# A change to a kernel

A Trainium2 kernel in raw Bass. Each change is traced through the code before it is run; then its result is given, and at the end why.

## The inputs

From the reference program:

~~~python
D_MODEL = 1024
BATCH = 1
SEQ = 512
DEPTH = 2
F_WIDTH = D_MODEL
F_GROUP_DIM = 128
F_GROUPS = F_WIDTH // F_GROUP_DIM
RET_HEADS = 4
RET_DK = D_MODEL // RET_HEADS
RET_DV = D_MODEL // RET_HEADS
RET_QK = RET_HEADS * RET_DK
RET_V = RET_HEADS * RET_DV
CHUNK = 128
ROPE_BASE = 10000.0
DECAY_OFFSET_FWD = 0.0
DECAY_OFFSET_BWD = 0.5
D_FF = 2816
CONV_WIDTH = 3
N_MOD = 6
EPS = 1e-6
IN_SIZES = (F_WIDTH, RET_QK, RET_QK, RET_V, RET_V, D_MODEL, D_MODEL)
D_IN = F_WIDTH + 2 * RET_QK + 2 * RET_V + 2 * D_MODEL
DEPTH_2 = 1
CTX_LEN = 256
GRID_W = 64
N_MOD_2 = 9
M_HEADS = 4
M_HD = 128
M_W = M_HEADS * M_HD
CONV_W = 3
POOL_WINDOWS = (2, 4, 8, 16)
POOL_GROUPS = len(POOL_WINDOWS)
POOL_W = 512
POOL_GW = POOL_W // POOL_GROUPS
MIX_W = M_W + POOL_W
M_COLS = 3 * M_W + 4 * M_HEADS
IN_COLS = M_COLS + POOL_W
_drawn_inputs = setup_inputs
def setup_inputs(seed=0):
    out = dict(first_inputs(seed))
    for name, value in second_inputs(seed + 1).items():
        if name != "x":
            out[name + "_2"] = value
    return out
def setup_inputs(seed=0):
    import zlib
    import numpy as np
    out = dict(_drawn_inputs(seed))
    spreads = {}
    factors = {'norm1_g': 6.387,
     'norm2_g': 5.009,
     'conv_b': 5.343,
     'conv_b_2': 3.691,
     'i_bias_2': 8.0,
     'head_norm_2': 4.978}
    for name, (base, spread) in spreads.items():
        noise = np.random.default_rng([zlib.crc32(name.encode()), seed]).standard_normal(out[name].shape)
        drawn = base * np.exp(spread * noise) if base else spread * noise
        out[name] = __import__('jax').numpy.asarray(drawn.astype(out[name].dtype))
    for name, factor in factors.items():
        out[name] = (out[name] * factor).astype(out[name].dtype)
    return out
~~~

## The kernel

This version passes the check below. Parts that the changes do not touch are left out, as marked.

~~~python
from contextlib import ExitStack
import numpy as np
import concourse.bass as bass
from concourse import mybir
F32 = mybir.dt.float32
F32R = mybir.dt.float32r
ALU = mybir.AluOpType
ACT = mybir.ActivationFunctionType
S = 512
C = 256
D = 1024
DT = 8
FF = 2816
NH = 4
# ... lines 15 to 30 left out
        for half in range(2) for q in range(4)]
# ... lines 32 to 39 left out
    def __init__(self, name, sem, plan, step=1):
        self.name, self.sem, self.step, self.n = name, sem, step, 0
# ... lines 42 to 44 left out
    def up(self, *names):
        self.n += self.step
        for name in names:
            self.value[name] = self.n
        return self.step
# ... lines 50 to 55 left out
    def wait_ge(self, signal, *name):
        value = signal.at(name)
        if self.passed.get(signal.name, 0) < value:
            self.passed[signal.name] = value
            self.e.wait_ge(signal.sem, value)
class Ring:
# ... lines 62 to 66 left out
    def wait(self, lane, i):
        if self.freed[i] is not None:
            signal, was = self.freed[i]
            lane.wait_ge(signal, *was)
    def hand(self, i, signal, *freed):
        self.freed[i] = (signal, freed)
    def take(self, lane, name, signal, *freed):
        i = self.n % self.size
        self.n += 1
        self.wait(lane, i)
        before = self.freed[i]
        self.freed[i] = (signal, freed)
        self.place[name] = i, before and (before[0].name, before[1])
        return i
# ... lines 81 to 87 left out
        self.n, self.kk, self.due, self.done = 0, 0, None, set()
# ... lines 89 to 110 left out
        which, l, v, half, q = MODS[m]
# ... lines 112 to 114 left out
        for _ in range(2 if self.kk == 0 else 1):
# ... lines 116 to 131 left out
def program(nc, ws, wm, xT, cT, params, consts, sel_d, out, plan):
# ... lines 133 to 135 left out
    with ctx:
# ... lines 137 to 139 left out
        def sb(name, shape, dt=F32, stack=None):
            return (stack or ctx).enter_context(nc.sbuf_tensor(name, shape, dt))
        mm = signal("mm")
        whi, hi, ev, sq = (signal(n) for n in ("whi", "hi", "ev", "sq"))
        wlo, lo, dv, ssq, acc, modv = (signal(n) for n in ("wlo", "lo", "dv", "ssq", "acc", "modv"))
        plo, pssq, power, padd = (signal(n) for n in ("plo", "pssq", "pow", "padd"))
        landed = [signal(f"ws{i}", 16) for i in range(NS)]
        modl = [signal(f"md{i}", 16) for i in range(6)]
        par_in, idn_in, dft_in, x_in, c_in, rope_in, sel_in, mask_in, stored = (
# ... lines 149 to 152 left out
        HH = sb("HH", [128, DT, S], F32R)
        HL = sb("HL", [128, DT, S], F32R)
# ... lines 155 to 157 left out
        GLf = GL[:, :, :].rearrange("p a b -> p (a b)")
        X = sb("X", [128, DT, S])
# ... lines 160 to 166 stand in the diff
        CS = sb("CS", [128, 8])
        CS2 = sb("CS2", [128, 8, 2])
        AB = sb("AB", [128, 8])
        V4 = sb("V4", [128, 8])
        HM = sb("HM", [128, 4])
        OC = sb("OC", [128, 3])
        IDN = sb("IDN", [128, 128])
        ONE = sb("ONE", [128, 128])
        VM = sb("VM", [128, 8])
        ONR = sb("ONR", [128, 128], F32R)
# ... lines 177 to 190 left out
        DV = sb("DV", [128, 8])
# ... lines 192 to 197 left out
        PS = [ctx.enter_context(nc.psum_tensor(f"ps{i}", [128, S], F32)) for i in range(8)]
        STAT, MODP, DEN = PS[6], PS[7], PS[7]
        banks = Ring("banks", 6, plan)
# ... lines 201 to 203 left out
        sn = Ring("sn", 2, plan)
        def SA(*name):
            return SCR[:, sa.of(*name), :]
# ... lines 207 to 210 left out
        def SN(*name):
            return SCR[:, 5 + sn.of(*name), :]
# ... lines 213 to 218 left out
        def hx(k, n=S):
# ... lines 220 to 278 left out
        def tensor(e):
            pe = Lane(e)
            cur = {"n": -1, "used": 8}
            def block(*specs):
                if cur["used"] + len(specs) > 8:
                    cur["n"] += 1
                    cur["used"] = 0
                    if dry:
                        chunks.append([])
                    pe.wait_ge(wlo, "w", cur["n"])
                if dry:
                    chunks[cur["n"]].extend(specs)
                a = cur["used"] * 128
                cur["used"] += len(specs)
                b = cur["used"] * 128
                return WH[:, cur["n"] % NW, a:b], WL[:, cur["n"] % NW, a:b]
            def close():
                cur["used"] = 8
            def mm3(o, wh, wl, mh, ml, start, stop):
                e.matmul(o, wh, mh, start=start, stop=False)
                e.matmul(o, wh, ml, start=False, stop=False)
                return e.matmul(o, wl, mh, start=False, stop=stop)
            def ended(inst, *names):
                inst.then_inc(mm.sem, mm.up(*names, ("w", cur["n"])))
                for name in names:
                    upto[name] = cur["n"]
            def done(inst, *names):
                inst.then_inc(mm.sem, mm.up(*names))
                for name in names:
                    upto[name] = cur["n"]
            def take_bank(name, freed_by, *freed):
                return PS[banks.take(pe, name, freed_by, *freed)]
            def lin(name, nk, spec, mov, o, ready=None, bg=True):
                for k in range(nk):
                    if ready:
                        pe.wait_ge(lo, *ready(k))
                    wh, wl = block(spec(k))
                    inst = mm3(o, wh, wl, *mov(k), k == 0, k == nk - 1)
                    if k == nk - 1:
                        ended(inst, name)
                    elif cur["used"] == 8:
# ... lines 320 to 336 stand in the diff
                before = MODS[MODS.index((which, l, v, half, 0)) - 1][:3] if (which, l, v) != ("ada", 0, 0) else None
                if half == 0 and before:
# ... lines 339 to 346 left out
                done(inst, ("mod", which, l, v, half))
            walk = Walk(total=mod_total)
            stat = {"free": None, "sums": None}
            def stat_free():
# ... lines 351 to 380 stand in the diff
                    pe.wait_ge(lo, "dft")
                    pe.wait_ge(lo, "uf", l, g)
                    uh, ul = GHf[:, 16 * S:16 * S + 640], GLf[:, 16 * S:16 * S + 640]
                    for t in range(4):
# ... lines 385 to 388 left out
                        if t == 2:
                            mm3(o, uh[:, 512:640], ul[:, 512:640], CH[:, 0:128], CL[:, 0:128], False, True)
                    done(inst, ("cd", l, g))
# ... lines 392 to 398 stand in the diff
                        lin(("u", l, g), 8, lambda k: ("w_in", l, k * 128, g * 128), hx, p[:, :])
                    if g:
# ... lines 401 to 433 left out
                def part_b(h, first=None, second=None):
                    close()
                    v = [take_bank(("v", l, h, t), lo, "v", l, h, t) for t in range(4)]
                    for k in range(8):
                        wh, wl = block(*[("w_in", l, k * 128, (24 + 2 * h + c) * 128) for c in range(2)])
                        for t in range(4):
                            mh, ml = HH[:, k, t * 128:t * 128 + 128], HL[:, k, t * 128:t * 128 + 128]
# ... lines 441 to 462 left out
                def part_d(h):
                    pe.wait_ge(lo, "v", l, h, 3)
                    for t in range(2):
                        p = take_bank(("y", l, h, t), dv, "y", l, h, t)
                        for jt in range(4):
                            a = (jt % 2) * 256 + t * 128
                            pe.wait_ge(plo, "s", l, h, jt)
                            inst = mm3(p[:, :], GH[:, 4 + jt // 2, a:a + 128], GL[:, 4 + jt // 2, a:a + 128],
# ... lines 471 to 477 stand in the diff
                part_b(0)
                part_c(0)
# ... lines 480 to 498 left out
                    p = take_bank(("o", l, n), dv, "x", "o", l, n)
                    lin(("o", l, n), 8, lambda k: ("w_out", l, k * 128, n * 128), slot, p[:, :], lambda k: ("mg", l, k))
# ... lines 501 to 508 stand in the diff
                    p = take_bank(("up", l, c), dv, "up", l, c)
                    lin(("up", l, c), 8, lambda k: ("ffn_up", l, k * 128, c * 128), hx, p[:, :])
                for half in range(2):
                    for jj in range(11):
                        j0 = half * 11 + jj
                        if j0 == 0:
# ... lines 515 to 521 stand in the diff
                    if half:
# ... lines 523 to 528 left out
            def context_norm():
                yield
                yield
                for t in range(DT):
# ... lines 533 to 552 stand in the diff
                for _ in range(DT):
# ... lines 554 to 560 stand in the diff
                for _ in range(DT):
                    yield
                yield from ada_norm(0, 0, S)
            def swiglu(who, f, half, n, mov, ready):
                for jj in range(11):
                    j0 = half * 11 + jj
                    p0 = take_bank(("sa", who, half, jj), ev, "sa", who, half, jj)
                    if jj == 0 and ready:
                        p1 = take_bank(("sb", who, half, jj), dv, "sb", who, half, jj)
                        lin2([("sa", who, half, jj), ("sb", who, half, jj)],
                             [lambda k, c=c: ("ffn_w_in", f, k * 128, c * 128) for c in (j0, 22 + j0)], mov,
                             [p0[:, 0:n], p1[:, 0:n]], ready)
                    else:
                        lin(("sa", who, half, jj), 8, lambda k: ("ffn_w_in", f, k * 128, j0 * 128), mov, p0[:, 0:n])
                        p1 = take_bank(("sb", who, half, jj), dv, "sb", who, half, jj)
                        lin(("sb", who, half, jj), 8, lambda k: ("ffn_w_in", f, k * 128, (22 + j0) * 128), mov, p1[:, 0:n])
                if half:
                    walk.drain()
                for nn in range(8):
                    p = take_bank(("sd", who, half, nn), dv if half else ev, "sd", who, half, nn)
                    lin(("sd", who, half, nn), 11, lambda k: ("ffn_w_out", f, (half * 11 + k) * 128, nn * 128),
                        lambda k: slot(k, n), p[:, 0:n], lambda k: ("shid", who, half, k))
# ... lines 583 to 586 left out
            token_mix(1)
# ... lines 588 to 596 stand in the diff
                yield from ada_norm(1, 0, S)
            walk.behind.append(x_norms())
            swiglu("c", 0, 1, C, hc, None)
# ... lines 600 to 603 left out
            pe.wait_ge(lo, "h", ("an", 1, 0), 7)
# ... lines 605 to 610 left out
            pe.wait_ge(lo, "h", ("an", 1, 1), 7)
            for h in range(NH):
                px = take_bank(("ux", h), dv, "ux", h)
                pc = take_bank(("uc", h), dv, "uc", h)
                for k in range(8):
                    wh, wl = block(("w_in2", 0, k * 128, h * 128))
# ... lines 617 to 624 left out
            for k in range(8):
                wh, wl = block(*[("w_in2", 0, k * 128, 512 + q * 128) for q in range(4)])
# ... lines 627 to 639 left out
            for k in range(8):
                wh, wl = block(("gate", 0, k * 128, 0))
# ... lines 642 to 646 left out
            for k in range(8):
                wh, wl = block(*[("w_in2", 0, k * 128, 1552 + q * 128) for q in range(4)])
# ... lines 649 to 657 left out
            pe.wait_ge(idn_in, "idn")
# ... lines 659 to 693 left out
            def score_bank(*name):
                n = SCORES[name]
                if n < 2:
                    banks.wait(pe, 4 + n % 2)
# ... lines 698 to 713 left out
            def sums(h, c):
                if c == 0:
                    if h < 2:
                        for d in range(2):
                            banks.wait(pe, 2 * h + d)
# ... lines 719 to 725 left out
                for d in range(2):
# ... lines 727 to 732 left out
                    for q in range(a // 128, b // 128):
                        o = DEN[:, 2 * (d * 4 + q):2 * (d * 4 + q) + 2]
                        at = q * 128 - a
                        e.matmul(o, eh[:, at:at + 128], ONR[:, 0:2], start=(c == 0 and d == 0 and q == 0), stop=False,
# ... lines 737 to 748 stand in the diff
                running_max(0, d)
# ... lines 750 to 752 left out
            for h in range(NH):
                more = h + 1 < NH
                for c in range(5):
# ... lines 756 to 758 left out
                    elif 2 <= c < 4 and more:
                        running_max(h + 1, c - 2)
# ... lines 761 to 767 stand in the diff
                    stat_free()
                    q_and_k(h + 1, 0, STAT)
# ... lines 770 to 777 left out
            def early_tile(nn):
# ... lines 779 to 783 left out
                for k in (0, 1, 2, 4, 5, 6, 7):
                    pe.wait_ge(lo, *(("po", k - 4) if k > 3 else ("mix", k)))
                    wh, wl = block(("w_out2", 0, k * 128, nn * 128))
                    inst = mm3(p[:, :], wh, wl, *hx(k), k == 0, False)
                    if cur["used"] == 8:
                        ended(inst)
                upto[("early", nn)] = cur["n"]
            early_tile(0)
# ... lines 792 to 798 stand in the diff
                pe.wait_ge(lo, "mix", 3)
                wh, wl = block(("w_out2", 0, 3 * 128, nn * 128))
                ended(mm3(PS[WOB[nn]][:, :], wh, wl, *hx(3), False, True), ("wo", nn))
            for nn in range(4, 8):
# ... lines 803 to 805 left out
                    pe.wait_ge(ev, "wo", nn - 6)
# ... lines 807 to 819 stand in the diff
            at = {"w": 0}
            def weights(name=None, ahead=AHEAD):
                want = -1 if name is None else upto.get(name, -1)
                while at["w"] <= min(want + ahead, len(chunks) - 1):
                    i = at["w"]
                    src, wh, _ = low_stage(i)
# ... lines 826 to 828 left out
                    e.activation(wh, src, ACT.Copy).then_inc(whi.sem, whi.up(("w", i)))
# ... lines 830 to 835 left out
            def high(dst, src, *name, **more):
                e.activation(dst, src, ACT.Identity if "bias" in more else ACT.Copy, **more).then_inc(hi.sem, hi.up(name))
            def take(name, freed_by, *freed):
                return SCR[:, sa.take(act, name, freed_by, *freed), :]
            def square(k, t, src, n, first=False):
                if first:
                    if k in FIRST_SQUARE:
# ... lines 843 to 849 stand in the diff
                    affine_one(k, t, n, dst, bias)
# ... lines 851 to 853 left out
            def token_mix(l):
# ... lines 855 to 871 left out
                for g in range(8):
# ... lines 873 to 877 left out
                    e.activation(U, bank("u", l, g)[:, :], ACT.Copy).then_inc(ev.sem, ev.up(("u", l, g)))
# ... lines 879 to 885 left out
                    elif l:
                        act.wait_ge(mm, "dn", l - 1, 1, 7)
# ... lines 888 to 985 left out
            def conv_ffn(l):
# ... lines 987 to 992 left out
                for half in range(2):
                    for jj in range(11):
# ... lines 995 to 1010 left out
                        act.wait_ge(mm, *(("o", l, 7) if half == 0 else ("dn", l, 0, 7)))
# ... lines 1012 to 1015 left out
                    for n in range(8):
                        weights(("dn", l, half, n))
                        walk.tick()
                        if half:
                            act.wait_ge(dv, "x", "dn", l, 1, n)
# ... lines 1021 to 1031 left out
            def ada_norm(j, col, n, dst):
                walk.need("mod", 0, 3 * j)
                walk.need("mod", 0, 3 * j + 1)
                yield
                yield
                for t in range(DT):
                    affine_one(("an", j, col), t, n, dst, lambda t: MOD2[:, 24 * j + t, col:col + 1])
                    yield
            def ada_out(j, col, n, xt, more):
                k = ("ao", j, col)
                walk.need("mod", 0, 3 * j + 2)
                yield
                yield
                for t in range(DT):
                    if more and t:
                        act.wait_ge(*out_added(k, t - 1))
                        square(("an",) + more, t - 1, xt(t - 1), n, first=t == 1)
                    if more and t == DT - 1:
                        act.wait_ge(*out_added(k, t))
                        square(("an",) + more, t, xt(t), n)
                    yield
# ... lines 1053 to 1061 left out
            def swiglu(who, f, half, n, zt):
# ... lines 1063 to 1077 left out
                for nn in range(8):
# ... lines 1079 to 1081 left out
                    if half == 0:
                        if who == "c" and nn == 0:
                            act.wait_ge(modv, "mod", 0, 8)
                        e.activation(zt(nn), bank("sd", who, 0, nn)[:, 0:n], ACT.Copy).then_inc(ev.sem, ev.up(("sd", who, 0, nn)))
# ... lines 1086 to 1174 left out
            def running_max(h, d):
                act.wait_ge(mm, "mx", h, d)
                act.wait_ge(padd, "out+", ("ao", 0, 0), 6)
                e.activation(maximum(h, d), STAT[:, :], ACT.Copy).then_inc(ev.sem, ev.up(("mx", h, d)))
# ... lines 1179 to 1214 left out
            def weigh(h, c):
                for d in range(2):
# ... lines 1217 to 1219 left out
                    if n >= 4:
                        act.wait_ge(mm, "sum", *WEIGHED_OF[n - 4])
                    high(GH[:, 14 + n % 4, 0:b - a], SW("e", h, c, d)[:, 0:b - a], "e", h, c, d)
# ... lines 1223 to 1233 stand in the diff
                    e.activation(SSQ[:, :], SN("dn", h, 0), ACT.Square).then_inc(sq.sem, sq.up(("hn", h)))
            def head_norm(h):
# ... lines 1236 to 1242 left out
            for h in range(NH):
                more = h + 1 < NH
# ... lines 1245 to 1268 left out
            for nn in range(8):
# ... lines 1270 to 1274 left out
                e.activation(Z[:, nn, :], PS[WOB[nn]][:, :], ACT.Copy).then_inc(ev.sem, ev.up(("wo", nn)))
# ... lines 1276 to 1286 left out
        def vector(e):
            dve = Lane(e)
            at = {"w": 0}
            def weights(name=None, ahead=AHEAD):
                want = -1 if name is None else upto.get(name, -1)
                while at["w"] <= min(want + ahead, len(chunks) - 1):
                    i = at["w"]
                    src, wh, wl = low_stage(i)
                    dve.wait_ge(whi, "w", i)
                    e.tensor_tensor(wl, src, wh.bitcast(F32), ALU.subtract).then_inc(wlo.sem, wlo.up(("w", i)))
                    at["w"] += 1
            def mod_mac(m, kk):
# ... lines 1299 to 1304 left out
                for d in range(nv):
# ... lines 1306 to 1308 left out
                    if k == 0:
# ... lines 1310 to 1312 left out
                        e.tensor_scalar(ACC[:, d, :], src, c, None, ALU.mult).then_inc(acc.sem, acc.up(*names))
# ... lines 1314 to 1328 left out
            def made(inst, *name):
                inst.then_inc(dv.sem, dv.up(name))
            def take(name, freed_by, *freed):
                return SCR[:, 4 + sd.take(dve, name, freed_by, *freed), :]
            def low(dst, src, high_part, *name):
                dve.wait_ge(hi, *name)
                e.tensor_tensor(dst, src, high_part.bitcast(F32), ALU.subtract).then_inc(lo.sem, lo.up(name))
            def low_of(dst, src, high_part, scalar, op, *name):
                dve.wait_ge(hi, *name)
                e.scalar_tensor_tensor(out=dst, in0=src, scalar=scalar, in1=high_part.bitcast(F32), op0=op,
                                       op1=ALU.subtract).then_inc(lo.sem, lo.up(name))
            def add_square(k, t, n):
                dve.wait_ge(sq, "sq", k, t)
                if t > 1:
                    s, name = added_by(k, t - 1)[0], added_by(k, t - 1)[1:]
                    dve.wait_ge(s, *name)
                e.tensor_tensor(SSQ[:, 0:n], SSQ[:, 0:n], SA("sq", k, t)[:, 0:n], ALU.add).then_inc(
                    ssq.sem, ssq.up(("sum", k, t)))
# ... lines 1347 to 1360 stand in the diff
            def affine_steps(k, n, src, dst, a_col, b_col):
                def low_part(t):
                    low_of(dst(t)[1], SD("aff", k, t)[:, 0:n], dst(t)[0], b_col(t), ALU.add, "h", k, t)
                for t in range(DT):
                    T = take(("aff", k, t), lo, "h", k, t)[:, 0:n]
                    dve.wait_ge(mm, "bc", k)
# ... lines 1367 to 1375 left out
            def token_mix(l):
# ... lines 1377 to 1388 left out
                else:
                    dve.wait_ge(mm, "dn", l - 1, 1, 7)
# ... lines 1391 to 1399 left out
                for g in range(8):
# ... lines 1401 to 1415 left out
                    dve.wait_ge(hi, "uf2", l, g)
# ... lines 1417 to 1469 left out
                def part_c(h):
                    dve.wait_ge(mask_in, "mask", l, h)
                    for jt in range(4):
                        T = take(("s", l, h, jt), plo, "s", l, h, jt)
                        dve.wait_ge(mm, "s", l, h, jt)
                        made(e.tensor_tensor(T, bank("s", l, h, jt)[:, :], MASK[:, 384 - 128 * jt:896 - 128 * jt], ALU.mult),
# ... lines 1476 to 1483 stand in the diff
                        made(e.tensor_tensor(T, bank("y", l, h, t)[:, :], T, ALU.mult), "y", l, h, t)
                def part_e(h):
                    dve.wait_ge(mm, "bc", ("r", l, h))
# ... lines 1487 to 1519 left out
                for n in range(8):
                    weights(("o", l, n))
                    walk.tick()
# ... lines 1523 to 1529 stand in the diff
                walk.need("ada", l, 4)
                k = ("n2", l)
# ... lines 1532 to 1538 left out
                for half in range(2):
# ... lines 1540 to 1564 left out
                    for n in range(8):
                        weights(("dn", l, half, n))
                        walk.tick()
                        dve.wait_ge(mm, "dn", l, half, n)
# ... lines 1569 to 1581 stand in the diff
                yield from ada_norm(0, 1, C, xc, hc)
            def ada_norm(j, col, n, src, dst):
                k = ("an", j, col)
                walk.need("mod", 0, 3 * j)
                walk.need("mod", 0, 3 * j + 1)
                dve.wait_ge(modv, "mod", 0, 3 * j + 1)
                scale_of(k, MOD2[:, 24 * j + 8:24 * j + 16, col], par("npre", j * 8, 8))
                rms_first(k, n)
                yield
                yield
                dve.wait_ge(dv, "ab", k)
                if k != ("an", 0, 1):
                    dve.wait_ge(*x_written(k))
                yield from affine_steps(k, n, src, dst, lambda t: AB[:, t:t + 1], lambda t: MOD2[:, 24 * j + t, col:col + 1])
            def ada_out(j, col, res_w, n, zt, xt, more):
                k = ("ao", j, col)
                walk.need("mod", 0, 3 * j + 2)
                dve.wait_ge(modv, "mod", 0, 3 * j + 2)
                made(e.scalar_tensor_tensor(out=RC[:, :], in0=MOD2[:, 24 * j + 16:24 * j + 24, col], scalar=res_w,
                                            in1=par("npost", j * 8, 8), op0=ALU.mult, op1=ALU.mult), "rc", k)
                rms_first(k, n)
                yield
                yield
                dve.wait_ge(mm, "bc", k)
                dve.wait_ge(dv, "rc", k)
                for t in range(DT):
                    T = take(("out", k, t), *out_added(k, t))[:, 0:n]
                    made(e.scalar_tensor_tensor(out=T, in0=zt(t), scalar=RC[:, t:t + 1], in1=STAT[:, 0:n], op0=ALU.mult,
                                                op1=ALU.mult), "out", k, t)
                    if t % 2:
                        dve.wait_ge(dv, "out", k, t)
# ... lines 1613 to 1620 stand in the diff
                rms_first(k, S)
                yield
                yield
                for t in range(DT):
                    dve.wait_ge(mm, "bc", k)
# ... lines 1626 to 1631 left out
            def swiglu(who, f, half, n, zt):
                for jj in range(11):
                    pair = jj == 0 and half == 0
                    weights(("sb", who, half, jj) if pair else ("sa", who, half, jj))
                    walk.tick()
                    if not pair:
                        weights(("sb", who, half, jj))
                        walk.tick()
                    T = SA("sa", who, half, jj)[:, 0:n]
                    dve.wait_ge(mm, "sb", who, half, jj)
                    dve.wait_ge(ev, "sa", who, half, jj)
                    made(e.tensor_tensor(T, bank("sb", who, half, jj)[:, 0:n], T, ALU.mult), "sb", who, half, jj)
                    low(GL[:, jj, 0:n], T, GH[:, jj, 0:n], "shid", who, half, jj)
                if half:
                    walk.drain()
                for nn in range(8):
                    weights(("sd", who, half, nn))
                    walk.tick()
                    if half:
                        z = zt(nn)
# ... lines 1652 to 1658 stand in the diff
            e.memset(OC[:, 1:2], 1.0 / 256).then_inc(dv.sem, dv.up(("oc1",)))
            e.memset(OC[:, 2:3], 1.0 / 128).then_inc(dv.sem, dv.up(("oc2",)))
# ... lines 1661 to 1752 left out
                walk.step()
# ... lines 1754 to 1761 stand in the diff
                weights(("qk", h, which))
# ... lines 1763 to 1792 left out
            def denominators(h):
                dve.wait_ge(ev, "fc")
                dve.wait_ge(ev, "den", h)
                for d in range(2):
# ... lines 1797 to 1808 stand in the diff
                dve.wait_ge(mm, "sum", h, 5, 1)
                made(e.tensor_tensor(T, PS[2 * (h % 2) + d][:, :], T, ALU.mult), "nrm", h, d)
# ... lines 1811 to 1813 left out
                    made(e.tensor_tensor(A, A, T, ALU.add), "hh", h)
            def head_norm(h):
                A = SN("dn", h, 0)
                dve.wait_ge(mm, "bc", ("hn", h))
                dve.wait_ge(sq, "hn", h)
                made(e.scalar_tensor_tensor(out=A, in0=A, scalar=par("hn", h), in1=STAT[:, :], op0=ALU.mult, op1=ALU.mult), "hn1", h)
# ... lines 1820 to 1826 left out
            for h in range(NH):
                more = h + 1 < NH
# ... lines 1829 to 1851 left out
            for i in range(3):
                sd.hand(i, lo, "mix", NH - 1)
            for nn in range(8):
# ... lines 1855 to 1861 stand in the diff
            for _ in ada_norm(2, 0, S, xx, hx):
                pass
            swiglu("y", 1, 0, S, zx)
# ... lines 1865 to 1867 left out
        def gpsimd(e):
            pool = Lane(e)
            def root(k, n):
# ... lines 1871 to 1876 stand in the diff
                if t > 1:
                    s, name = added_by(k, t - 1)[0], added_by(k, t - 1)[1:]
                    pool.wait_ge(s, *name)
                e.tensor_tensor(SSQ[:, :], SSQ[:, :], SA("sq", k, t), ALU.add).then_inc(pssq.sem, pssq.up(("sum", k, t)))
# ... lines 1881 to 1887 left out
            def low(dst, src, high_part, *name):
                pool.wait_ge(hi, *name)
                e.tensor_tensor(dst, src, high_part.bitcast(F32), ALU.subtract).then_inc(plo.sem, plo.up(name))
# ... lines 1891 to 1897 stand in the diff
                scores_low(l, 0)
# ... lines 1899 to 1901 left out
                        scores_low(l, h + 1)
# ... lines 1903 to 1909 stand in the diff
            root(("an", 1, 0), S)
            out(0, 1, C, xc)
            root(("an", 1, 1), C)
# ... lines 1913 to 1926 left out
        def sync(e):
# ... lines 1928 to 1941 left out
            e.dma_start(IDN[:, :], consts[:, 0:128]).then_inc(idn_in.sem, idn_in.up(("idn",)))
# ... lines 1943 to 1951 left out
            for i in range(NS, nch):
# ... lines 1953 to 1956 left out
                if i == select_at:
                    sp.wait_ge(lo, "h", ("an", 1, 1), 7)
# ... lines 1959 to 1966 left out
        NORMS = [("n1", 0), *[("r", 0, h) for h in range(NH)], ("n2", 0),
                 ("n1", 1), *[("r", 1, h) for h in range(NH)], ("n2", 1),
                 ("an", 0, 1), ("fin",), ("an", 0, 0), ("ao", 0, 0), ("an", 1, 0), ("ao", 0, 1), ("an", 1, 1),
                 *[("hn", h) for h in range(NH)], ("ao", 1, 0), ("an", 2, 0), ("ao", 2, 0)]
# ... lines 1971 to 1973 left out
        def added_by(k, t):
            return (pssq if k == ("n1", 0) or (k == ("an", 0, 0) and t % 2) else ssq), "sum", k, t
# ... lines 1976 to 1980 left out
        block = ctx.enter_context(nc.Block())
# ... lines 1982 to 2080 left out
    for i, specs in enumerate(chunks):
# ... lines 2082 to 2093 left out
~~~

## The check

Each version is built for the chip and then run in the instruction-level simulator with its race detector on. The run must end, and the outputs must be finite and agree with the reference within bounds. A version can fail by a data race, a semaphore race, a deadlock, NaN or inf, wrong values, a read of memory that it has not written, or a refusal by the build. The simulator fills memory that was never written with NaN and refuses most reads of bytes that still belong to an earlier tile.

## Change 1, to the kernel above

~~~diff
--- before.py
+++ after.py
@@ -160,7 +160,6 @@
         Z = sb("Z", [128, DT, S])
         SCR = sb("SCR", [128, 7, S])
         SSQ = sb("SSQ", [128, S])
-        DG = sb("DG", [128, S])
         PAR = sb("PAR", [128, NP])
         MOD = sb("MOD", [128, 2, 48])
         MOD2 = sb("MOD2", [128, 72, 2])
@@ -320,17 +319,23 @@
                         ended(inst)
                 if bg:
                     walk.tick()
-            def lin2(names, specs, mov, outs, ready):
+            def lin2(names, specs, mov, outs, norm):
                 close()
                 for k in range(8):
-                    pe.wait_ge(lo, *ready(k))
-                    for name, spec, o in zip(names, specs, outs):
-                        wh, wl = block(spec(k))
-                        inst = mm3(o, wh, wl, *mov(k), k == 0, k == 7)
+                    mh, ml = mov(k)
+                    blocks = [block(*[spec(k) for spec in specs])]
+                    pairs = [(blocks[0][0][:, a:a + 128], blocks[0][1][:, a:a + 128]) for a in (0, 128)]
+                    pe.wait_ge(hi, "h", norm, k)
+                    for (wh, wl), o in zip(pairs, outs):
+                        e.matmul(o, wh, mh, start=k == 0, stop=False)
+                        e.matmul(o, wl, mh, start=False, stop=False)
+                    pe.wait_ge(lo, "h", norm, k)
+                    for name, (wh, wl), o in zip(names, pairs, outs):
+                        inst = e.matmul(o, wh, ml, start=False, stop=k == 7)
                         if k == 7:
                             ended(inst, name)
-                        elif cur["used"] == 8:
-                            ended(inst)
+                    if k < 7 and cur["used"] == 8:
+                        ended(inst)
                 walk.tick()
             def mod_total(which, l, v, half):
                 nv = 1 if which == "ada" else 2
@@ -351,30 +356,38 @@
                 if stat["free"]:
                     s, name = stat["free"]
                     pe.wait_ge(s, *name)
-            def rms_first(k, n, oc, freed_by, *summed):
-                pe.wait_ge(freed_by, *summed)
+            def warm(n):
+                pe.wait_ge(dv, "ones")
+                for _ in range(n):
+                    e.matmul(PS[7][:, 256:384], ONR[:, :], ONR[:, :], start=True, stop=True)
+            def rms_first(k, n, oc, last):
+                pe.wait_ge(*(added_by(k, last - 1) if last > 1 else (sq, "sq", k, 0)))
                 stat_free()
                 for t in range(n // 128):
-                    inst = e.matmul(STAT[:, t:t + 1], SSQ[:, t * 128:t * 128 + 128], OC[:, oc:oc + 1],
-                                    start=True, stop=True)
+                    e.matmul(STAT[:, t:t + 1], SSQ[:, t * 128:t * 128 + 128], OC[:, oc:oc + 1],
+                             start=t == 0, stop=False, skip_group_check=True)
+                pe.wait_ge(sq, "sq", k, last)
+                for t in range(n // 128):
+                    inst = e.matmul(STAT[:, t:t + 1], SA("sq", k, last)[:, t * 128:t * 128 + 128], OC[:, oc:oc + 1],
+                                    start=False, stop=True, skip_group_check=True)
                 done(inst, ("ss", k))
+            def spread(col, t):
+                return e.matmul(STAT[:, t * 128:t * 128 + 128], col.to_broadcast([128, 128]), IDN[:, :], start=True, stop=True)
             def rms_last(k, n, freed_by, *freed):
-                pe.wait_ge(dv, "dg", k)
+                pe.wait_ge(power, k)
+                pe.wait_ge(idn_in, "idn")
                 for t in range(n // 128):
-                    inst = e.matmul(STAT[:, t * 128:t * 128 + 128], ONE[:, :], DG[:, t * 128:t * 128 + 128],
-                                    start=True, stop=True)
+                    inst = spread(V4[:, 4 + t:5 + t], t)
                 done(inst, ("bc", k))
                 stat["free"] = (freed_by, freed)
             def token_mix(l):
                 walk.need("ada", l, 0)
                 walk.need("ada", l, 1)
-                if l == 0:
-                    rms_first(("n1", l), S, 0, pssq, "sum", ("n1", l), 7)
-                else:
-                    rms_first(("n1", l), S, 0, ssq, "sum", ("n1", l), 7)
+                warm(10)
+                rms_first(("n1", l), S, 0, 7)
+                warm(10)
                 rms_last(("n1", l), S, dv, "aff", ("n1", l), 7)
-                def h_ready(k):
-                    return "h", ("n1", l), k
+                warm(10)
                 def channel_dft(g):
                     p = take_bank(("cd", l, g), lo, "cd", l, g)
                     pe.wait_ge(dv, "zero", l)
@@ -392,7 +405,7 @@
                 pair = [take_bank(("u", l, g), ev, "u", l, g) for g in range(2)]
                 lin2([("u", l, 0), ("u", l, 1)],
                      [lambda k: ("w_in", l, k * 128, 0), lambda k: ("w_in", l, k * 128, 128)], hx,
-                     [p[:, :] for p in pair], h_ready)
+                     [p[:, :] for p in pair], ("n1", l))
                 for g in range(8):
                     if g >= 2:
                         p = take_bank(("u", l, g), ev, "u", l, g)
@@ -471,7 +484,7 @@
                                        GH[:, 6 + jt, :], GL[:, 6 + jt, :], jt == 0, jt == 3)
                         done(inst, ("y", l, h, t))
                 def sums(h):
-                    rms_first(("r", l, h), S, 1, ssq, "sum", ("r", l, h), 1)
+                    rms_first(("r", l, h), S, 1, 1)
                 def factors(h):
                     rms_last(("r", l, h), S, dv, "yn", l, h, 1)
                 part_a(0)
@@ -501,8 +514,11 @@
             def conv_ffn(l):
                 walk.need("ada", l, 3)
                 walk.need("ada", l, 4)
-                rms_first(("n2", l), S, 0, ssq, "sum", ("n2", l), 7)
+                warm(10)
+                rms_first(("n2", l), S, 0, 7)
+                warm(10)
                 rms_last(("n2", l), S, dv, "aff", ("n2", l), 7)
+                warm(10)
                 if l:
                     walk.behind.append(context_norm())
                 def up(c):
@@ -515,7 +531,7 @@
                             pair = [take_bank(("up", l, c), dv, "up", l, c) for c in (0, 22)]
                             lin2([("up", l, 0), ("up", l, 22)],
                                  [lambda k, c=c: ("ffn_up", l, k * 128, c * 128) for c in (0, 22)], hx,
-                                 [p[:, :] for p in pair], lambda k: ("h", ("n2", l), k))
+                                 [p[:, :] for p in pair], ("n2", l))
                         else:
                             up(j0)
                             up(22 + j0)
@@ -533,20 +549,25 @@
                     if t % 2:
                         yield
                 yield from ada_norm(0, 1, C)
-            def ada_norm(j, col, n):
+            def ada_norm(j, col, n, alone=0):
                 k = ("an", j, col)
                 walk.need("mod", 0, 3 * j)
                 walk.need("mod", 0, 3 * j + 1)
-                rms_first(k, n, 0, pssq if k == ("an", 0, 0) else ssq, "sum", k, 7)
+                warm(alone)
+                rms_first(k, n, 0, 7)
+                warm(alone)
                 yield
                 rms_last(k, n, dv, "aff", k, 7)
+                warm(alone)
                 yield
                 for _ in range(DT):
                     yield
-            def ada_out(j, col, n):
+            def ada_out(j, col, n, alone=0):
                 k = ("ao", j, col)
                 walk.need("mod", 0, 3 * j + 2)
-                rms_first(k, n, 0, ssq, "sum", k, 7)
+                warm(alone)
+                rms_first(k, n, 0, 7)
+                warm(alone)
                 yield
                 rms_last(k, n, dv, "out", k, 7)
                 yield
@@ -554,7 +575,7 @@
                     yield
             def closing_norm():
                 k = ("fin",)
-                rms_first(k, S, 0, ssq, "sum", k, 7)
+                rms_first(k, S, 0, 7)
                 yield
                 rms_last(k, S, dv, "fin", 7)
                 yield
@@ -588,9 +609,9 @@
             conv_ffn(1)
             walk.need("mod", 0, 8)
             walk.behind.append(closing_norm())
-            swiglu("c", 0, 0, C, hc, lambda k: ("h", ("an", 0, 1), k))
+            swiglu("c", 0, 0, C, hc, ("an", 0, 1))
             walk.drain()
-            swiglu("x", 0, 0, S, hx, lambda k: ("h", ("an", 0, 0), k))
+            swiglu("x", 0, 0, S, hx, ("an", 0, 0))
             swiglu("x", 0, 1, S, hx, None)
             def x_norms():
                 yield from ada_out(0, 0, S)
@@ -737,12 +758,17 @@
                                  skip_group_check=True)
                         inst = e.matmul(o, el[:, at:at + 128], ONR[:, 0:2], start=False, stop=(c == 5), skip_group_check=True)
                     done(inst, ("sum", h, c, d))
+            def head_sums(h):
+                pe.wait_ge(sq, "hn", h)
+                stat_free()
+                for t in range(4):
+                    inst = e.matmul(STAT[:, t:t + 1], SSQ[:, t * 128:t * 128 + 128], OC[:, 2:3], start=True, stop=True)
+                done(inst, ("ss", ("hn", h)))
             def normalize(h, d):
-                pe.wait_ge(dv, "dgs", h, d)
+                pe.wait_ge(dv, "dinv", h)
                 stat_free()
-                T = SN("dn", h, d)
                 for t in range(4):
-                    inst = e.matmul(STAT[:, t * 128:t * 128 + 128], ONE[:, :], T[:, t * 128:t * 128 + 128], start=True, stop=True)
+                    inst = spread(DV[:, 4 * d + t:4 * d + t + 1], t)
                 done(inst, ("nb", h, d))
                 stat["free"] = (ev, ("nb", h, d))
             for d in range(2):
@@ -761,7 +787,7 @@
                     if c:
                         sums(h, c - 1)
                     if c == 3 and h:
-                        rms_first(("hn", h - 1), S, 2, sq, "hn", h - 1)
+                        head_sums(h - 1)
                     elif c == 4 and h:
                         rms_last(("hn", h - 1), S, dv, "hn1", h - 1)
                 if more:
@@ -792,7 +818,7 @@
             for d in range(2):
                 normalize(NH - 1, d)
                 early_tile(1 + d)
-            rms_first(("hn", NH - 1), S, 2, sq, "hn", NH - 1)
+            head_sums(NH - 1)
             early_tile(3)
             rms_last(("hn", NH - 1), S, dv, "hn1", NH - 1)
             for nn in range(4):
@@ -807,13 +833,14 @@
                 lin(("wo", nn), 8, lambda k: ("w_out2", 0, k * 128, nn * 128), hx, PS[WOB[nn]][:, :])
             for nn in range(2, 8):
                 banks.hand(WOB[nn], ev, "wo", nn)
-            for _ in ada_out(1, 0, S):
+            for _ in ada_out(1, 0, S, 10):
                 pass
-            for _ in ada_norm(2, 0, S):
+            warm(70)
+            for _ in ada_norm(2, 0, S, 10):
                 pass
-            swiglu("y", 1, 0, S, hx, lambda k: ("h", ("an", 2, 0), k))
+            swiglu("y", 1, 0, S, hx, ("an", 2, 0))
             swiglu("y", 1, 1, S, hx, None)
-            for _ in ada_out(2, 0, S):
+            for _ in ada_out(2, 0, S, 10):
                 pass
         def scalar(e):
             act = Lane(e)
@@ -843,7 +870,7 @@
                         act.wait_ge(mm, "ss", FIRST_SQUARE[k])
                     e.activation(SSQ[:, 0:n], src, ACT.Square).then_inc(sq.sem, sq.up(("sq", k, t)))
                 else:
-                    T = take(("sq", k, t), *added_by(k, t))
+                    T = take(("sq", k, t), *((mm, "ss", k) if t == (1 if k[0] == "r" else 7) else added_by(k, t)))
                     e.activation(T[:, 0:n], src, ACT.Square).then_inc(sq.sem, sq.up(("sq", k, t)))
             def affine(k, n, dst, bias):
                 for t in range(DT):
@@ -1223,11 +1250,14 @@
             def denominators(h):
                 act.wait_ge(mm, "sum", h, 5, 1)
                 if h:
-                    act.wait_ge(dv, "dgs", h - 1, 1)
+                    act.wait_ge(mm, "nb", h - 1, 1)
                 e.activation(DV[:, :], DEN[:, 0:16:2], ACT.Abs).then_inc(ev.sem, ev.up(("den", h)))
+            for i in range(2):
+                sn.hand(i, lo, "u", NH - 1, 1)
             def normalize(h, d):
                 act.wait_ge(mm, "nb", h, d)
-                e.activation(SN("dn", h, d), STAT[:, :], ACT.Copy).then_inc(ev.sem, ev.up(("nb", h, d)))
+                T = SCR[:, 5 + sn.take(act, ("dn", h, d), *((lo, "mix", h) if d == 0 else (dv, "hh", h))), :]
+                e.activation(T, STAT[:, :], ACT.Copy).then_inc(ev.sem, ev.up(("nb", h, d)))
                 if d:
                     act.wait_ge(dv, "hh", h)
                     act.wait_ge(mm, "ss", ("hn", h - 1) if h else ("an", 1, 1))
@@ -1347,14 +1377,9 @@
             def rms_first(k, n):
                 nt = n // 128
                 dve.wait_ge(mm, "ss", k)
+                if NORMS.index(k):
+                    dve.wait_ge(power, NORMS[NORMS.index(k) - 1])
                 made(e.tensor_scalar(V4[:, 0:nt], STAT[:, 0:nt], EPS, None, ALU.add), "eps", k)
-                dve.wait_ge(power, k)
-                dve.wait_ge(idn_in, "idn")
-                if NORMS.index(k):
-                    dve.wait_ge(mm, "bc", NORMS[NORMS.index(k) - 1])
-                for t in range(nt):
-                    inst = e.tensor_scalar(DG[:, t * 128:t * 128 + 128], IDN[:, :], V4[:, 4 + t:5 + t], None, ALU.mult)
-                made(inst, "dg", k)
             def affine(k, n, src, dst, a_col, b_col, *more):
                 for _ in affine_steps(k, n, src, dst, a_col, b_col):
                     pass
@@ -1476,8 +1501,6 @@
                              "s", l, h, jt)
                 def part_d(h):
                     for t in range(2):
-                        if t:
-                            add_square(("r", l, h), 1, S)
                         T = SA("g", l, h, t)
                         dve.wait_ge(sq, "sq", ("r", l, h), t)
                         dve.wait_ge(ev, "g", l, h, t)
@@ -1523,7 +1546,7 @@
                     dve.wait_ge(mm, "o", l, n)
                     made(e.scalar_tensor_tensor(out=X[:, n, :], in0=bank("o", l, n)[:, :], scalar=MOD[:, l, 16 + n:17 + n],
                                                 in1=X[:, n, :], op0=ALU.mult, op1=ALU.add), "x", "o", l, n)
-                    if n:
+                    if 0 < n < 7:
                         add_square(("n2", l), n, S)
             def conv_ffn(l):
                 walk.need("ada", l, 3)
@@ -1569,13 +1592,13 @@
                         made(e.scalar_tensor_tensor(out=X[:, n, :], in0=bank("dn", l, half, n)[:, :],
                                                     scalar=MOD[:, l, 40 + n:41 + n], in1=X[:, n, :], op0=ALU.mult,
                                                     op1=ALU.add), "x", "dn", l, half, n)
-                        if half and n:
+                        if half and 0 < n < 7:
                             add_square(("fin",) if l else ("n1", 1), n, S)
             def context_norm():
                 yield
                 yield
                 for t in range(DT):
-                    if t:
+                    if 0 < t < 7:
                         add_square(("an", 0, 1), t, C)
                     if t % 2:
                         yield
@@ -1613,8 +1636,6 @@
                         made(e.tensor_tensor(xt(t), xt(t), T, ALU.add), "out+", k, t)
                     if more and t > 1:
                         add_square(("an",) + more, t - 1, n)
-                    if more and t == DT - 1:
-                        add_square(("an",) + more, t, n)
                     yield
             def closing_norm():
                 k = ("fin",)
@@ -1652,7 +1673,7 @@
                         dve.wait_ge(mm, "sd", who, 1, nn)
                         dve.wait_ge(ev, "sd", who, 0, nn)
                         made(e.tensor_tensor(z, bank("sd", who, 1, nn)[:, 0:n], z, ALU.add), "sd", who, 1, nn)
-                        if nn:
+                        if 0 < nn < 7:
                             add_square(("ao", {"c": 0, "x": 0, "y": 2}[who], 1 if who == "c" else 0), nn, n)
             e.memset(ONE[:, :], 1.0).then_inc(dv.sem, dv.up(("one",)))
             e.memset(OC[:, 0:1], 1.0 / 1024).then_inc(dv.sem, dv.up(("oc0",)))
@@ -1754,8 +1775,6 @@
             pool_low(3)
             for i in range(5):
                 sw.hand(i, lo, "u", NH - 1, 1)
-            for i in range(2):
-                sn.hand(i, lo, "u", NH - 1, 1)
             def take_wide(name, freed_by, *freed):
                 return SCR[:, sw.take(dve, name, freed_by, *freed), :]
             def q_and_k(h, which, P):
@@ -1797,12 +1816,6 @@
                     made(e.tensor_tensor(DV[:, 4 * d:4 * d + 4], DV[:, 4 * d:4 * d + 4], GC[:, 6:10, 32 * d + h], ALU.max), "dmax", h)
                 dve.wait_ge(dv, "dmax", h)
                 made(e.reciprocal(DV[:, :], DV[:, :]), "dinv", h)
-                dve.wait_ge(dv, "dinv", h)
-                for d in range(2):
-                    T = SCR[:, 5 + sn.take(dve, ("dn", h, d), *((lo, "mix", h) if d == 0 else (dv, "hh", h))), :]
-                    for t in range(4):
-                        inst = e.tensor_scalar(T[:, t * 128:t * 128 + 128], IDN[:, :], DV[:, 4 * d + t:4 * d + t + 1], None, ALU.mult)
-                    made(inst, "dgs", h, d)
             def normalize(h, d):
                 T = SN("dn", h, d)
                 dve.wait_ge(ev, "nb", h, d)
@@ -1855,7 +1868,7 @@
                 weights(("wo", nn))
                 if nn >= 4:
                     walk.tick()
-                if nn:
+                if 0 < nn < 7:
                     add_square(("ao", 1, 0), nn, S)
             for _ in ada_out(1, 0, 1.0, S, zx, xx, (2, 0)):
                 pass
@@ -1871,6 +1884,8 @@
                 nt = n // 128
                 pool.wait_ge(dv, "eps", k)
                 pool.wait_ge(dv, "ones")
+                if NORMS.index(k):
+                    pool.wait_ge(mm, "bc", NORMS[NORMS.index(k) - 1])
                 e.tensor_tensor(V4[:, 4:4 + nt], V4[:, 0:nt], HM[:, 0:nt], ALU.pow).then_inc(power.sem, power.up((k,)))
             def add_square(k, t):
                 pool.wait_ge(sq, "sq", k, t)
@@ -1891,7 +1906,7 @@
             def scores_low(l, h):
                 for jt in range(4):
                     low(GL[:, 6 + jt, :], SD("s", l, h, jt), GH[:, 6 + jt, :], "s", l, h, jt)
-            for t in range(1, DT):
+            for t in range(1, DT - 1):
                 add_square(("n1", 0), t)
             for l in range(2):
                 root(("n1", l), S)
@@ -1903,7 +1918,7 @@
                 root(("n2", l), S)
             root(("an", 0, 1), C)
             root(("fin",), S)
-            for t in range(1, DT, 2):
+            for t in range(1, DT - 1, 2):
                 add_square(("an", 0, 0), t)
             root(("an", 0, 0), S)
             out(0, 0, S, xx)
~~~

### Trace

1. Hunks in order.
- `DG` is deleted: 512 fp32, 2 KiB per partition.
- PE `lin2` splits its waits into `hi` then `lo`, and takes both blocks in one `block` call.
- PE adds `warm` (PS[7][:, 256:384], `ONR`). `rms_first` becomes two passes. `spread` and `rms_last` read `V4` and `IDN`.
- Callers pass `last` or a norm key. `ada_norm` and `ada_out` gain `alone`.
- Heads gain `head_sums`; `normalize` reads `DV`.
- Act: the last square's slot is freed by `mm "ss"`; `denominators` waits on `nb`; act takes the `sn` slots.
- DVE: the diagonals, the `dg`/`dgs` signals and the last `add_square` go; `eps` waits on the previous `power`.
- Pool: `pow` waits on the previous `bc`; the square loops end at DT - 1.

2. `lin2`. `close()` sets used to 8, so k=0 opens a chunk. Each k takes two blocks of 128 columns: 0:256 at k=0, 768:1024 at k=3. There used is 8 and `ended(inst)` closes the chunk. k=4..7 fill the second. At k=7 each name gets its own `ended`. The spec order in `chunks` is unchanged. The slices `a:a+128` for 0 and 128 match the two specs.

3. Do the products survive the new order? wh·mh starts at k=0, wl·mh follows, and wh·ml stops at k=7; the two outputs are separate banks. `mh` is read after `hi "h", norm, k`, the very name `low_of` waits on before reading the high part. `ml` is read after `lo`. The sum is the same three terms.

4. `rms_first`, first pass. t=0 has `start=True` and clears the bits of bank 6; t=1..3 have `start=False` on other columns. By the Trainium skill's PSUM page, those find clear bits and overwrite. The second pass has `start=False` on set bits and adds. The result is (SSQ + last square)·OC, which is the earlier full sum. `stat_free()` precedes the first write.

5. Which sum does it wait for? For last=7 it is `added_by(k, 6)`. For ("n1",0) that is pool's `pssq`, and pool runs t=1..6. For ("an",0,0), t=6 is even, so `ssq`; pool runs 1, 3, 5, and each add waits for its predecessor. For "r", last=1, the wait is `sq "sq", k, 0`, the square written straight into SSQ. DVE adds elsewhere run 1..6, and `ada_out` adds t-1 for t=2..7, also 1..6. The DVE lines for even t of ("an",0,0) are left out. No add of t=7 remains in printed code, so no double count shows.

6. Is the last square's slot safe? Its release moved to `(mm, "ss", k)` with t 1 for "r" and 7 otherwise, matching PE's `last`. That signal sits on the final reading matmul. Could act block on it before PE can reach it? For ("fin",), act's later `sa` takes can stall on it, but PE's `walk.behind` holds `closing_norm`, stepped from the ticks, and the first `lin2` tick comes after one pair. For the "r" norms, the order of PE parts between `part_d` and `sums` is left out, so that case is not settled on the printed lines.

7. `spread`. The stationary operand is `col.to_broadcast([128, 128])`, the moving one `IDN`: out[m,n] = sum over k of V[k]·IDN[k,n] = V[n]. ONE·diag(V) gave the same. Both are fp32 SBUF operands with partitions from dim 0, the stationary one with a zero element step. The `idn_in` wait moved to PE's `rms_last`.

8. `V4` reuse. DVE writes columns 0:4 after the previous `power`, so pool has finished reading them. Pool writes 4:8 after the previous `bc`, so PE has finished reading them. PE reads after `power, k`. Since `power` follows `eps`, DVE's read of STAT also precedes the `bc` writes to bank 6. NORMS agrees with the printed root order (an 0 1, fin, an 0 0, ...).

9. Heads. `spread(DV[:, ...])` follows `dv "dinv", h`, on the in-place reciprocal. Act rewrites DV only after `mm "nb", h-1, 1`, which is the last PE read. Closed on both sides.

10. The `sn` slots now change writer. Could act overwrite bytes DVE still uses in SCR 5 or 6? Act first waits `mm "nb", h, d`, which follows `dinv`, a DVE completion later in its queue than earlier scratch work. Two takes per head: d=0 always lands in slot 0, freed by `lo "mix"`; d=1 in slot 1, freed by `dv "hh"`. DVE reads after `ev "nb"`. Act also runs `sn.hand` before its head loop. The removed `bc` wait on DVE had guarded only DG, and the removed `idn` wait DG and the deleted `dgs` diagonals; its STAT readers keep their own `mm "bc"` waits.

11. `warm` operands. It reads `ONR` after `dv "ones"`. The line that raises "ones" is left out, though pool already relies on it. The output is columns 256:384 of bank 7. DEN uses columns 0..15; its accumulation is over before `ada_out(1, ...)`, and the other calls precede the heads, so its bits are not cleared mid-group.

12. Bank 7 is also MODP. In `token_mix`, `walk.need("ada", l, 1)` ends with PE's total into MODP, read by the engine that raises `modv`. Then `warm(10)` writes the same bank with only the `ones` wait. Are they ordered? The only printed guard is in `mod_total` (`if half == 0 and before`), and it covers the next total, not `warm`. The reader and MODP's columns are left out. The columns presumably differ, so no byte is shared and `start=True` clears only bits, which the reader does not use. By the skill's PSUM page, a PE write beside a VectorE or ScalarE read in one bank and quadrant is a collision on the chip even at disjoint columns. This stays an open exposure.

13. Weighing. The arithmetic, bit handling, V4, DV and slot reuse close on printed waits. The riskiest access is `warm` into PS[7] beside the MODP reader: it has byte separation but no ordering line. Next is the "r" slot release. If the version fails, a bank conflict at the first `warm(10)` is the likeliest form. On balance, a pass is expected, resting on `pe.wait_ge(power, k)` and pool's `bc` wait for the V4/STAT chain.

Verdict before the run: it passes the check (chance of passing: 64 in 100).

### Result

The version failed with a data race.

~~~text
PsumBankConflict: PSUM bank conflict (core 0): DVE READ(ps7) and the earlier PE WRITE(ps7) both use PSUM bank 7, partitions 0-31, and nothing orders them: the earlier instruction is PE instruction #26 and engine DVE is only synchronized with PE instructions through #16.
Prior Instruction I-83 :  PE Matmult out=[dt.float32@ps7_set+256:[[512, 128], [1, 128]]] in=[dt.float32r@ONR_set:[[128, 128], [1, 128]], dt.float32r@ONR_set:[[128, 128], [1, 128]]] start_tensor_calc=True stop_tensor_calc=True tile_size=(128, 128) tile_position=(0, 0) 
Current Instruction I-22038 : DVE TensorTensor wait:S[s_mm]>=4 out=[dt.float32@MOD_set+8:[[96, 128], [1, 8]]] in=[dt.float32@ps7_set:[[512, 128], [1, 8]], dt.float32@PAR_set+64:[[730, 128], [1, 8]]] op=AluOpType.add  update:S[s_modv]++1
~~~

## Trying a fix

Step 12 found it: I-83, PE #26, is a `warm` write to PS[7] columns 256:384; I-22038 is the MODP read, columns 0:8, synchronized through PE #16 by `mm` >= 4. `warm` needs a bank whose readers have finished; the `banks` ring already records their release signals.

~~~diff
--- before.py
+++ after.py
@@ -360,5 +360,6 @@
                 pe.wait_ge(dv, "ones")
                 for _ in range(n):
-                    e.matmul(PS[7][:, 256:384], ONR[:, :], ONR[:, :], start=True, stop=True)
+                    banks.wait(pe, banks.n % 6)
+                    e.matmul(PS[banks.n % 6][:, 256:384], ONR[:, :], ONR[:, :], start=True, stop=True)
             def rms_first(k, n, oc, last):
                 pe.wait_ge(*(added_by(k, last - 1) if last > 1 else (sq, "sq", k, 0)))
~~~

Bank 7 gets no more `warm` writes. The next ring bank is written only after its recorded release, and its next taker is a later PE write that starts afresh; the ring itself does not move. `warm(0)` takes no bank wait. At each printed nonzero call the earlier tiles are complete, so no cycle shows. The unexercised remainder of the change, chiefly the "r" square slot and the new `sn` owner, is the main risk. Chance of passing: 70 in 100.

The patched version passed the check.

The pass confirms that moving `warm` off bank 7 removes the reported conflict and that the rest of the change holds in the simulator; the patched version was not run on a chip. It cures the fault and keeps every `warm` call. Each group of filler matmuls now also waits for the last recorded reader of the next ring bank, if the ring has recorded one. The loop repeats that wait, but `Lane.wait_ge` emits it at most once. Part of `Ring` and many users of its banks are left out, so that the recorded release covers every reader rests on the run, not on printed lines alone. Another place to mend would be a PE wait on `modv` for the last modulation total before each group; it was not run.

## Why change 1 failed

A PSUM bank must be ordered between engines by bank and quadrant. On a chip (not run), the Trainium skill's PSUM page says a TensorE write overlapping a VectorE read there raises `PSUM_COLLISION`, even at disjoint columns, and the reader mostly gets wrong data. Before the change no filler matmul wrote bank 7; its modulation totals had the guard in `mod_total`.

The trace in hindsight. Step 12 found the right place: "`warm(10)` writes the same bank with only the `ones` wait." It even cited the bank-and-quadrant rule, yet left the pair as an "open exposure". Step 13 then leaned on "byte separation", which that rule makes irrelevant, and forecast a pass on the V4/STAT chain.

The printed code pointed to a failure, although the reader and most of `Walk` are left out. The modulation total ends in `done(inst, ("mod", which, l, v, half))`, the reader must run after that signal, and nothing printed between `walk.need("ada", l, 1)` and `warm(10)` waits on `modv`. The check lists a data race as a failure, and the result reports the bank conflict as one, without any shared byte.

Step 11 said that the calls other than `ada_out(1, ...)` precede the heads. `warm(70)`, `ada_norm(2, 0, S, 10)` and `ada_out(2, 0, S, 10)` follow them. The DEN groups are closed by then, so its conclusion about their bits is unaffected. Step 13 also said that slot reuse closes, although step 6 had left the "r" slot release unsettled. The patched version keeps that release unchanged and passed the simulator.

To carry over. When a change adds filler matmuls into a PSUM bank, list every other user of the same bank and quadrants under all the bank's aliases, and find a wait ordering each one on another engine. Disjoint columns do not help, since both the message and the PSUM page go by bank and quadrant, not by byte.
